# Two-layer transformer with spatial gating, latent attention, memory attention and gated FFN

A Trainium2 kernel in Tile, and a series of changes to it. Each change is traced through the code, then its result is given.

The kernel keeps the residual stream feature-major in `self.x` and streams every large weight through `chunk`, which loads it on the Sync queue and splits it into a rounded high part and a remainder, so that `mm_fm` and `mm_tm` accumulate three partial products in PSUM. `start` prepares memory keys and values, `layer_a` applies spatial gating and memory attention, `layer_b` applies causal latent attention with rotary parts plus memory attention, and `ffn` follows each layer with a three-tap convolution and a gated product. Side work is threaded between weight chunks through `hooks`, called at fixed chunk numbers inside `gemm_fm` and `gemm_tm`. The pools `cp`, `wp` and `ap` and eight PSUM banks stay open throughout, while `mk`, `st`, `la`, `lb`, `lt`, `lp`, `ff` and `fin` open and close with their phases. Semaphores come from the recorded reads and writes of tiles, and tiles of one tag share that tag's slots in the order of their first writes.

## The inputs

The reference program's inputs, by name, type and shape:

~~~text
x: float32 [1, 256, 2048]
mem: float32 [1, 256, 2048]
positions: int32 [1, 256]
g_mix: float32 [2, 2048]
g_ffn: float32 [2, 2048]
g_final: float32 [2048]
w_in_a: float32 [1, 2048, 3584]
g_v: float32 [1, 1536]
w_sp: float32 [1, 12, 128, 128]
b_sp: float32 [1, 12, 128]
g_kv: float32 [2048]
w_kv_a: float32 [2048, 576]
g_kv_lat: float32 [512]
w_in_b: float32 [1, 2048, 1024]
g_q_lat: float32 [1, 512]
w_uq: float32 [1, 512, 2304]
w_uk: float32 [1, 512, 12, 128]
w_uv: float32 [1, 512, 12, 128]
g_mem: float32 [2, 2048]
w_mem_kv: float32 [2, 2048, 1024]
w_out: float32 [2, 2048, 2048]
w_ffn_up: float32 [2, 2048, 11264]
conv_w: float32 [2, 3, 11264]
conv_b: float32 [2, 11264]
w_ffn_down: float32 [2, 5632, 2048]
~~~

## The kernel

This version passes the check below.

~~~python
import math
from contextlib import ExitStack
import concourse.bass as bass
import concourse.tile as tile
from concourse import mybir
from concourse.masks import make_identity
F32 = mybir.dt.float32
F32R = mybir.dt.float32r
I32 = mybir.dt.int32
BF16 = mybir.dt.bfloat16
AF = mybir.ActivationFunctionType
ALU = mybir.AluOpType
AX = mybir.AxisListType
P = 128
D = 2048
S = 256
NB = D // P
GH = 12
GW = GH * 128
MH = 4
MW = 512
FF = 5632
FB = FF // P
QR = 512
KR = 512
ROPE = 64
HALF = ROPE // 2
THETA = 10000.0
EPS = 1e-6
FF_GROUPS = (4, 4, 3)
def exact_pieces(value, bits, count):
    pieces, rest = [], value
    for _ in range(count):
        e = math.floor(math.log2(rest)) if rest > 0 else 0
        q = 2.0 ** (e - bits + 1)
        p = math.floor(rest / q) * q
        pieces.append(p)
        rest -= p
        if rest <= 0:
            break
    return pieces
def two_pi_pieces(scale, bits, count):
    from fractions import Fraction
    digits = Fraction(
        "6.283185307179586476925286766559005768394338798750211641949889184615632812572417997256069650684234136"
    ) * Fraction(scale)
    out = []
    rest = digits
    for _ in range(count):
        e = 0
        while Fraction(2) ** (e + 1) <= rest:
            e += 1
        while Fraction(2) ** e > rest:
            e -= 1
        q = Fraction(2) ** (e - bits + 1)
        p = (rest // q) * q
        out.append(float(p))
        rest -= p
    return out
class Kernel:
    def __init__(self, ctx, tc, t, out):
        self.tc, self.nc, self.t, self.out = tc, tc.nc, t, out
        self.ctx = ctx
        self.n = 0
        pool = lambda name, bufs=1, **k: ctx.enter_context(tc.tile_pool(name=name, bufs=bufs, **k))
        self.cp = pool("cp")
        self.wp = pool("wp")
        self.ap = pool("ap")
        self.ps = pool("ps", 8, space=bass.MemoryType.PSUM)
    def uid(self, s):
        self.n += 1
        return f"{s}_{self.n}"
    def psum(self, dt=F32):
        return self.ps.tile([P, 512], dt, tag="ps", name=self.uid("ps"))
    def tmp(self, pool, shape, tag, bufs=2, dt=F32):
        return pool.tile(shape, dt, tag=tag, name=self.uid(tag), bufs=bufs)
    def chunk(self, src, nk, ncol, gains=None, twice=False, heads=None):
        nc, n = self.nc, nk * ncol
        raw = self.wp.tile([P, 1024], F32, tag="raw", name=self.uid("raw"), bufs=5)
        hi = self.wp.tile([P, 1024], F32R, tag="whi", name=self.uid("whi"), bufs=3)
        lo = self.wp.tile([P, 1024], F32R, tag="wlo", name=self.uid("wlo"), bufs=3)
        view = lambda x: x[:, :n].rearrange("p (k c) -> p k c", k=nk)
        nc.sync.dma_start(out=view(raw), in_=src)
        if twice:
            both = lambda x: x.rearrange("p (k o c) -> p k o c", o=2, c=ncol)
            for k in range(nk):
                s = slice(k * ncol, (k + 1) * ncol)
                for o in range(2):
                    h = both(hi)[:, k, o, :]
                    nc.scalar.activation(h, raw[:, s], AF.Copy, scale=gains[k])
                    nc.vector.scalar_tensor_tensor(both(lo)[:, k, o, :], raw[:, s], gains[k], h.bitcast(F32), ALU.mult, ALU.subtract)
            return tuple(x.rearrange("p (k c) -> p k c", k=nk) for x in (hi, lo))
        if heads is not None:
            s = view(raw).rearrange("p k (h c) -> p k h c", h=2)
            for c0, c1 in ((0, heads), (heads, ncol // 2)):
                o = lambda x: view(x)[:, :, 2 * c0 : 2 * c1].rearrange("p k (h c) -> p k h c", h=2)
                nc.scalar.activation(o(hi), s[:, :, :, c0:c1], AF.Copy)
                nc.vector.tensor_tensor(o(lo), s[:, :, :, c0:c1], o(hi).bitcast(F32), ALU.subtract)
            return view(hi), view(lo)
        if gains is None:
            nc.scalar.activation(hi[:, :n], raw[:, :n], AF.Copy)
            nc.vector.tensor_tensor(lo[:, :n], raw[:, :n], hi[:, :n].bitcast(F32), ALU.subtract)
        else:
            for k in range(nk):
                s = slice(k * ncol, (k + 1) * ncol)
                nc.scalar.activation(hi[:, s], raw[:, s], AF.Copy, scale=gains[k])
                nc.vector.scalar_tensor_tensor(
                    lo[:, s], raw[:, s], gains[k], hi[:, s].bitcast(F32), ALU.mult, ALU.subtract
                )
        return view(hi), view(lo)
    def rows(self, w, c0, ncol):
        v = w.rearrange("(k p) c -> p k c", p=P)
        return lambda k, nk: v[:, k : k + nk, c0 : c0 + ncol]
    def mm_fm(self, acc, wh, wl, x, first, last):
        mm = self.nc.tensor.matmul
        if last:
            mm(acc[:, S:], wl, x[:, :S], start=False, stop=False)
            mm(acc[:, :], wh, x, start=first, stop=True)
        else:
            mm(acc[:, :], wh, x, start=first, stop=False)
            mm(acc[:, S:], wl, x[:, :S], start=False, stop=False)
    def gemm_fm(self, src, kbs, nblk, rhs, evict, nk=2, gain=None, hooks={}):
        accs = [self.psum() for _ in range(nblk)]
        for c in range(0, len(kbs), nk):
            g = None if gain is None else [gain(kbs[c + i]) for i in range(nk)]
            hi, lo = self.chunk(src(kbs[c], nk), nk, nblk * P, g)
            for b in range(nblk):
                cols = slice(b * P, (b + 1) * P)
                for i in range(nk):
                    kk = c + i
                    self.mm_fm(accs[b], hi[:, i, cols], lo[:, i, cols], rhs(kbs[kk]), kk == 0, kk == len(kbs) - 1)
            for f in hooks.get(c // nk, ()):
                f()
        for b in range(nblk):
            evict(b, accs[b])
    def mm_tm(self, acc, x, tb, wh, wl, first, last):
        mm = self.nc.tensor.matmul
        xh, xl = x[:, tb * P : (tb + 1) * P], x[:, S + tb * P : S + (tb + 1) * P]
        mm(acc, xh, wh, start=first, stop=False)
        mm(acc, xh, wl, start=False, stop=False)
        mm(acc, xl, wh, start=False, stop=last)
    def gemm_tm(self, src, nkb, ncol, lhs, evict, nk=2, gain=None, hooks={}):
        accs = [self.psum() for _ in range(2)]
        for c in range(0, nkb, nk):
            g = None if gain is None else [gain(c + i) for i in range(nk)]
            hi, lo = self.chunk(src(c, nk), nk, ncol, g)
            for tb in range(2):
                for i in range(nk):
                    k = c + i
                    self.mm_tm(accs[tb][:, :ncol], lhs(k), tb, hi[:, i, :], lo[:, i, :], k == 0, k == nkb - 1)
            for f in hooks.get(c // nk, ()):
                f()
        for tb in range(2):
            evict(tb, accs[tb])
    def join(self, acc, out=None):
        cr = self.tmp(self.cp, [P, S], "cr", 2)
        self.nc.scalar.activation(cr, acc[:, S:], AF.Copy)
        o = self.tmp(self.cp, [P, S], "js", 2) if out is None else out
        self.nc.vector.tensor_tensor(o, acc[:, :S], cr, ALU.add)
        return o
    def split(self, hl, x):
        nc = self.nc
        nc.scalar.activation(hl[:, :S], x, AF.Copy)
        nc.vector.tensor_tensor(hl[:, S:], x, hl[:, :S].bitcast(F32), ALU.subtract)
    def split_gain(self, hl, x, g):
        nc = self.nc
        nc.scalar.activation(hl[:, :S], x, AF.Copy, scale=g)
        nc.vector.scalar_tensor_tensor(hl[:, S:], x, g, hl[:, :S].bitcast(F32), ALU.mult, ALU.subtract)
    def rstd(self, out, sums, n, pool, tag):
        nc = self.nc
        shape = list(out.shape)
        v = self.tmp(pool, shape, tag + "v", 1)
        r = self.tmp(pool, shape, tag + "r", 1)
        q = self.tmp(pool, shape, tag + "q", 1)
        nc.vector.tensor_scalar(v, sums, 1.0 / n, EPS, ALU.mult, ALU.add)
        nc.scalar.activation(r, v, AF.Sqrt)
        nc.vector.reciprocal(r, r)
        nc.vector.tensor_tensor(q, r, r, ALU.mult)
        nc.vector.scalar_tensor_tensor(q, q, -0.5, v, ALU.mult, ALU.mult)
        nc.vector.scalar_tensor_tensor(out, q, 1.5, r, ALU.add, ALU.mult)
    def rstd_bc(self, out, ssum, n):
        acc = self.psum()
        self.nc.tensor.matmul(acc[:, :S], self.ones, ssum, start=True, stop=True)
        self.rstd(out, acc[:, :S], n, self.cp, "rb")
    def square_add(self, ssum, x, first, pool):
        nc = self.nc
        if first:
            nc.gpsimd.tensor_tensor(ssum, x, x, ALU.mult)
        else:
            q = self.tmp(pool, [P, S], "sq", 2)
            nc.gpsimd.tensor_tensor(q, x, x, ALU.mult)
            nc.gpsimd.tensor_tensor(ssum, ssum, q, ALU.add)
    def constants(self):
        nc, cp = self.nc, self.cp
        self.ident = cp.tile([P, P], F32, name="ident")
        make_identity(nc, self.ident)
        self.ones = cp.tile([P, P], F32, name="ones")
        nc.vector.memset(self.ones, 1.0)
        self.gT = cp.tile([P, 148], F32, name="gT")
        self.cT = cp.tile([P, 2, 4, FB * 2], F32, name="cT")
        self.g = {}
        self.ng = 0
    def masks(self):
        nc, cp = self.nc, self.cp
        self.keep = cp.tile([P, P], F32, name="keep")
        nc.gpsimd.memset(self.keep, 1.0)
        nc.gpsimd.affine_select(
            out=self.keep, in_=self.keep, compare_op=ALU.is_ge, fill=0.0, base=0, pattern=[[1, P]], channel_multiplier=-1
        )
        i4 = self.ident.rearrange("p (h a d) -> p h a d", h=2, a=2)
        self.swap = cp.tile([P, P], F32, name="swap")
        s4 = self.swap.rearrange("p (h a d) -> p h a d", h=2, a=2)
        for a in range(2):
            nc.gpsimd.tensor_copy(s4[:, :, a, :], i4[:, :, 1 - a, :])
        self.identb = cp.tile([P, P], BF16, name="identb")
        nc.vector.tensor_copy(self.identb, self.ident)
        self.maskb = cp.tile([P, P], BF16, name="maskb")
        m = self.gp.tile([P, P], F32, name="mask")
        nc.gpsimd.memset(m, 0.0)
        nc.gpsimd.affine_select(
            out=m, in_=m, compare_op=ALU.is_ge, fill=-1e30, base=0, pattern=[[-1, P]], channel_multiplier=1
        )
        nc.vector.tensor_copy(self.maskb, m)
    def gains(self, names):
        nc, t = self.nc, self.t
        raw = self.tmp(self.gp, [P, P], "graw", 2)
        r = 0
        for name in names:
            src = t[name] if len(t[name].shape) == 1 else t[name].rearrange("l d -> (l d)")
            src = src.rearrange("(k p) -> k p", p=P)
            n = src.shape[0]
            nc.sync.dma_start(out=raw[r : r + n, :], in_=src)
            self.g[name] = self.ng + r
            r += n
        acc = self.psum()
        nc.tensor.transpose(acc[:, :r], raw[:r, :], self.ident[:r, :r])
        nc.vector.tensor_copy(self.gT[:, self.ng : self.ng + r], acc[:, :r])
        self.ng += r
    def conv_consts(self, l):
        nc, t = self.nc, self.t
        nf = 2 * FB
        acc = self.psum()
        for j in range(4):
            cr = self.tmp(self.gp, [nf, P], "craw", 4)
            src = t["conv_w"][l, j] if j < 3 else t["conv_b"][l]
            nc.sync.dma_start(out=cr, in_=src.rearrange("(k p) -> k p", p=P))
            nc.tensor.transpose(acc[:, j * nf : (j + 1) * nf], cr, self.ident[:nf, :nf])
        nc.vector.tensor_copy(self.cT[:, l], acc[:, : 4 * nf].rearrange("p (j k) -> p j k", j=4))
    def gain(self, name, k):
        c = self.g[name] + k
        return self.gT[:, c : c + 1]
    def rope_angles(self, rt):
        nc, t = self.nc, self.t
        pi = rt.tile([2, P], I32, name="pos_i")
        nc.sync.dma_start(out=pi, in_=t["positions"].rearrange("b (a p) -> (b a) p", p=P))
        pf = rt.tile([2, P], F32, name="pos_f")
        nc.vector.tensor_copy(pf, pi)
        acc = self.psum()
        nc.tensor.transpose(acc[:, 0:2], pf, self.ident[:2, :2])
        pos = rt.tile([P, 2], F32, name="pos")
        nc.vector.tensor_copy(pos, acc[:, 0:2])
        inv = rt.tile([P, HALF], F32, name="inv")
        for i, v in enumerate(INV_FREQ):
            nc.gpsimd.memset(inv[:, i : i + 1], v)
        ang = rt.tile([P, 2, HALF], F32, name="ang")
        for a in range(2):
            nc.vector.tensor_scalar(ang[:, a, :], inv, pos[:, a : a + 1], None, ALU.mult)
        k = rt.tile([P, 2, HALF], F32, name="turns")
        magic = 12582912.0
        for scale, pieces in ((4096.0, two_pi_pieces(4096, 7, 9)), (1.0, two_pi_pieces(1, 10, 5))):
            nc.vector.tensor_scalar(k, ang, 1.0 / (2 * math.pi * scale), magic, ALU.mult, ALU.add)
            nc.vector.tensor_scalar(k, k, magic, None, ALU.subtract)
            for p in pieces:
                nc.vector.scalar_tensor_tensor(ang, k, -p, ang, ALU.mult, ALU.add)
        nc.vector.tensor_scalar(ang, ang, 3.1415925, -3.1415925, ALU.min, ALU.max)
        cos = rt.tile([P, 2, 4, HALF], F32, name="cos")
        sin = rt.tile([P, 2, 4, HALF], F32, name="sin")
        nc.scalar.activation(sin[:, :, 1, :], ang, AF.Sin)
        nc.scalar.activation(k, ang, AF.Sin, scale=0.5)
        nc.vector.tensor_tensor(k, k, k, ALU.mult)
        for j in range(4):
            nc.vector.tensor_scalar(cos[:, :, j, :], k, -2.0, 1.0, ALU.mult, ALU.add)
            if j != 1:
                nc.vector.tensor_scalar(sin[:, :, j, :], sin[:, :, 1, :], 1.0 if j == 3 else -1.0, None, ALU.mult)
        self.rope = cos, sin
    def rope_tables(self):
        nc, cp = self.nc, self.cp
        self.cosT = cp.tile([P, S], F32, name="cosT")
        self.sinT = cp.tile([P, S], F32, name="sinT")
        acc = self.psum()
        for i, x in enumerate(self.rope):
            for a in range(2):
                nc.tensor.transpose(acc[:, i * S + a * P : i * S + (a + 1) * P], x[:, a].rearrange("p j d -> p (j d)"), self.ident)
        nc.vector.tensor_copy(self.cosT, acc[:, :S])
        nc.vector.tensor_copy(self.sinT, acc[:, S:])
    def token_load(self, src, tok, h):
        c = slice(h * 512, (h + 1) * 512)
        for tb in range(2):
            self.nc.sync.dma_start(out=tok[tb][:, c], in_=src[tb * P : (tb + 1) * P, c])
    def token_transpose(self, tok, h, put):
        for k in range(4 * h, 4 * h + 4, 2):
            acc = self.psum()
            for i in range(2):
                for tb in range(2):
                    self.nc.tensor.transpose(
                        acc[:, i * S + tb * P : i * S + (tb + 1) * P], tok[tb][:, (k + i) * P : (k + i + 1) * P], self.ident
                    )
            put(k, acc)
    def token_rstd(self, tok, pool, rt):
        nc = self.nc
        sums = self.tmp(pool, [P, 2], "sums", 1)
        for tb in range(2):
            part = self.tmp(pool, [P, 4], "part", 2)
            for j in range(4):
                junk = self.tmp(pool, [P, 512], "junk", 2)
                nc.scalar.activation(junk, tok[tb][:, j * 512 : (j + 1) * 512], AF.Square, accum_out=part[:, j : j + 1])
            nc.vector.tensor_reduce(sums[:, tb : tb + 1], part, AX.X, ALU.add)
        self.rstd(rt, sums, D, self.cp, "rt")
    def spread(self, out, r):
        nc = self.nc
        acc = self.psum()
        for tb in range(2):
            dg = self.tmp(self.cp, [P, P], "diag", 2)
            nc.vector.tensor_scalar(dg, self.ident, r[:, tb : tb + 1], None, ALU.mult)
            nc.tensor.matmul(acc[:, tb * P : (tb + 1) * P], self.ones, dg, start=True, stop=True)
        nc.scalar.activation(out, acc[:, :S], AF.Copy)
    def start(self):
        nc, t, tc = self.nc, self.t, self.tc
        self.x = self.ap.tile([P, NB, S], F32, name="xT")
        self.xhl = self.ap.tile([P, NB, 512], F32R, tag="xhl", name=self.uid("xhl"))
        mhl = self.ap.tile([P, NB, 512], F32R, tag="big", name=self.uid("memhl"))
        self.kT = [pool.tile([P, MH, S], F32, name=self.uid("kT")) for pool in (self.mk, self.cp)]
        self.mv = [pool.tile([P, 2, MW], F32, name=self.uid("mv")) for pool in (self.mk, self.cp)]
        self.rt = self.cp.tile([P, 2], F32, name="rt0")
        self.rb = self.tmp(self.cp, [P, S], "rbc", 2)
        with tc.tile_pool(name="st", bufs=1) as st:
            self.gp = st
            mtok = [st.tile([P, D], F32, name=f"mtok{tb}") for tb in range(2)]
            xtok = [st.tile([P, D], F32, name=f"xtok{tb}") for tb in range(2)]
            mrt = st.tile([P, 2], F32, name="mrt")
            mrb = st.tile([P, S], F32, name="mrb")
            def put_mem(k, acc):
                a = acc.rearrange("p (k s) -> p k s", k=2)
                hi = mhl[:, k : k + 2, :S]
                nc.scalar.activation(hi, a, AF.Copy)
                nc.vector.tensor_tensor(mhl[:, k : k + 2, S:], a, hi.bitcast(F32), ALU.subtract)
            def put_x(k, acc):
                for i in range(2):
                    self.split_gain(self.xhl[:, k + i, :], acc[:, i * S : (i + 1) * S], self.gain("g_mix", k + i))
                nc.scalar.activation(self.x[:, k : k + 2, :], acc.rearrange("p (k s) -> p k s", k=2), AF.Copy)
            def mem_piece(h):
                return lambda: (self.token_load(t["mem"][0], mtok, h), self.token_transpose(mtok, h, put_mem))
            load = lambda h: lambda: self.token_load(t["x"][0], xtok, h)
            trans = lambda h: lambda: self.token_transpose(xtok, h, put_x)
            self.token_load(t["mem"][0], mtok, 0)
            self.gains(("g_mem",))
            self.token_transpose(mtok, 0, put_mem)
            hooks = [
                {
                    0: [mem_piece(1)], 2: [mem_piece(2)], 4: [mem_piece(3)],
                    5: [lambda: self.token_rstd(mtok, st, mrt), lambda: self.gains(("g_mix", "g_ffn", "g_final", "g_kv"))],
                    6: [self.masks],
                    7: [lambda: self.spread(mrb, mrt)],
                },
                {
                    0: [load(0), load(1)], 1: [load(2), load(3)], 3: [trans(0)], 5: [trans(1)],
                    6: [lambda: self.gains(("g_v", "g_kv_lat", "g_q_lat"))],
                },
                {0: [trans(2)], 2: [trans(3)], 4: [lambda: self.token_rstd(xtok, st, self.rt)]},
                {1: [lambda: self.spread(self.rb, self.rt)], 2: [lambda: self.conv_consts(0)], 4: [lambda: self.conv_consts(1)]},
            ]
            for l in range(2):
                w = t["w_mem_kv"][l]
                kT, v = self.kT[l], self.mv[l]
                def ek(b, acc):
                    nc.gpsimd.tensor_tensor(kT[:, b, :], self.join(acc), mrb, ALU.mult)
                def ev(tb, acc):
                    nc.scalar.activation(v[:, tb, :], acc, AF.Copy, scale=mrt[:, tb : tb + 1])
                m = lambda k: mhl[:, k, :]
                g = lambda k: self.gain("g_mem", l * NB + k)
                self.gemm_fm(self.rows(w, 0, MW), list(range(NB)), MH, m, ek, gain=g, hooks=hooks[2 * l])
                self.gemm_tm(self.rows(w, MW, MW), NB, MW, m, ev, gain=g, hooks=hooks[2 * l + 1])
    def memory_scores(self, l, h, q, pool):
        nc = self.nc
        acc = self.psum()
        for sb in range(2):
            nc.tensor.matmul(
                acc[:, sb * S : (sb + 1) * S], q[:, sb * P : (sb + 1) * P], self.kT[l][:, h, :], start=True, stop=True
            )
        scale = 128 ** -0.5
        a3 = acc.rearrange("p (a m) -> p a m", a=2)
        mx = self.tmp(pool, [P, 2], "mx", 4)
        nc.vector.tensor_reduce(mx, a3, AX.X, ALU.max)
        nc.vector.tensor_scalar(mx, mx, -scale, None, ALU.mult)
        p = self.tmp(pool, [P, 2, S], "mp", 2)
        den = self.tmp(pool, [P, 2], "den", 4)
        for sb in range(2):
            nc.scalar.activation(
                p[:, sb, :], a3[:, sb, :], AF.Exp, bias=mx[:, sb : sb + 1], scale=scale, accum_out=den[:, sb : sb + 1]
            )
        nc.vector.reciprocal(den, den)
        for sb in range(2):
            nc.vector.tensor_scalar(p[:, sb, :], p[:, sb, :], den[:, sb : sb + 1], None, ALU.mult)
        return p
    def memory_turn(self, p, pool, bufs=2):
        nc = self.nc
        acc = self.psum()
        for mb in range(2):
            for sb in range(2):
                nc.tensor.transpose(
                    acc[:, mb * S + sb * P : mb * S + (sb + 1) * P], p[:, sb, mb * P : (mb + 1) * P], self.ident
                )
        pT = self.tmp(pool, [P, 512], "pT", bufs)
        nc.scalar.activation(pT, acc, AF.Copy)
        return pT
    def memory_out(self, l, h, pT, hl):
        nc, v = self.nc, self.mv[l]
        o = self.psum()
        for mb in range(2):
            nc.tensor.matmul(o[:, :S], v[:, mb, h * P : (h + 1) * P], pT[:, mb * S : (mb + 1) * S], start=mb == 0, stop=mb == 1)
        self.split(hl[:, GH + h, :], o[:, :S])
    def add_residual(self, j, acc):
        nc, x = self.nc, self.x
        nc.vector.tensor_tensor(x[:, j, :], acc[:, :S], x[:, j, :], ALU.add)
        nc.vector.tensor_tensor(x[:, j, :], acc[:, S:], x[:, j, :], ALU.add)
    def new_hl(self):
        self.xhl = self.ap.tile([P, NB, 512], F32R, tag="xhl", name=self.uid("xhl"))
        self.ssum = self.tmp(self.cp, [P, S], "ssum", 2)
    def next_operand(self, j, gain):
        x = self.x[:, j, :]
        if gain is None:
            self.split(self.xhl[:, j, :], x)
        else:
            self.split_gain(self.xhl[:, j, :], x, gain)
        self.square_add(self.ssum, x, j == 0, self.cp)
    def w_out(self, l, hl, order):
        self.new_hl()
        def group(g):
            def evict(b, acc):
                self.add_residual(4 * g + b, acc)
                self.next_operand(4 * g + b, self.gain("g_ffn", l * NB + 4 * g + b))
            self.gemm_fm(self.rows(self.t["w_out"][l], g * 512, 512), order, 4, lambda k: hl[:, k, :], evict)
        for g in range(4):
            group(g)
    def ffn(self, l, after, later=lambda j: None):
        nc, t = self.nc, self.t
        rb = self.tmp(self.cp, [P, S], "rbc", 2)
        xhl, ssum = self.xhl, self.ssum
        first = {1: [lambda: self.rstd_bc(rb, ssum, D)]}
        up, down = t["w_ffn_up"][l], t["w_ffn_down"][l]
        with self.tc.tile_pool(name=self.uid("ff"), bufs=1) as fp:
            g0 = 0
            for part, ng in enumerate(FF_GROUPS):
                h = self.ap.tile([P, NB, 512], F32R, tag="big", name=self.uid("h"))
                def conv(b, acc):
                    a = self.tmp(fp, [P, S], "a", 2)
                    nc.gpsimd.tensor_tensor(a, self.join(acc), rb, ALU.mult)
                    c = self.tmp(fp, [P, S], "c", 3)
                    w = lambda j: self.cT[:, l, j, b : b + 1]
                    nc.scalar.activation(c, a, AF.Identity, scale=w(2), bias=w(3))
                    nc.vector.scalar_tensor_tensor(c[:, 1:], a[:, : S - 1], w(1), c[:, 1:], ALU.mult, ALU.add)
                    nc.vector.scalar_tensor_tensor(c[:, 2:], a[:, : S - 2], w(0), c[:, 2:], ALU.mult, ALU.add)
                    return c
                for g in range(g0, g0 + ng):
                    gate = self.tmp(fp, [P, 4, S], "gate", 2)
                    def eg(b, acc):
                        c = conv(4 * g + b, acc)
                        nc.scalar.activation(gate[:, b, :], c, AF.Silu)
                    def ev(b, acc):
                        c = conv(FB + 4 * g + b, acc)
                        hv = self.tmp(fp, [P, S], "hv", 2)
                        nc.vector.tensor_tensor(hv, gate[:, b, :], c, ALU.mult)
                        self.split(h[:, 4 * (g - g0) + b, :], hv)
                    ks = list(range(NB))
                    self.gemm_fm(self.rows(up, g * 512, 512), ks, 4, lambda k: xhl[:, k, :], eg, hooks=first if g == 0 else {})
                    self.gemm_fm(self.rows(up, FF + g * 512, 512), ks, 4, lambda k: xhl[:, k, :], ev)
                last = part == len(FF_GROUPS) - 1
                if last:
                    self.new_hl() if after is not None else None
                for j in range(4):
                    def ed(b, acc):
                        self.add_residual(4 * j + b, acc)
                        if last:
                            (self.next_operand if after is None else after)(4 * j + b)
                    dn = down[g0 * 512 : (g0 + ng) * 512]
                    hooks = {1 + b: [lambda b=b: later(4 * j - 4 + b)] for b in range(4)} if last and j > 0 else {}
                    self.gemm_fm(self.rows(dn, j * 512, 512), list(range(4 * ng)), 4, lambda k: h[:, k, :], ed, hooks=hooks)
                if last:
                    for b in range(4):
                        later(12 + b)
                g0 += ng
    def layer_a(self):
        nc, t, tc = self.nc, self.t, self.tc
        w, xhl, rt, rb = t["w_in_a"][0], self.xhl, self.rt, self.rb
        x = lambda k: xhl[:, k, :]
        ks = list(range(NB))
        with ExitStack() as ctx:
            la = ctx.enter_context(tc.tile_pool(name="la", bufs=1))
            vn = la.tile([P, 2, GW], F32, name="vn")
            vs = la.tile([P, 2, 3], F32, name="vs")
            zhooks = ({2: [lambda: self.rope_angles(la)]}, {4: [self.rope_tables]}, {})
            for c in range(3):
                def evz(tb, acc):
                    cols = slice(c * 512, (c + 1) * 512)
                    nc.scalar.activation(vn[:, tb, cols], acc, AF.Gelu, scale=rt[:, tb : tb + 1])
                    junk = self.tmp(la, [P, 512], "junk", 1)
                    nc.scalar.activation(junk, vn[:, tb, cols], AF.Square, accum_out=vs[:, tb, c : c + 1])
                self.gemm_tm(self.rows(w, GW + c * 512, 512), NB, 512, x, evz, hooks=zhooks[c])
            vt = la.tile([P, 2], F32, name="vt")
            vr = la.tile([P, 2], F32, name="vr")
            nc.vector.tensor_reduce(vt, vs, AX.X, ALU.add)
            self.rstd(vr, vt, GW, self.cp, "rt")
            for tb in range(2):
                nc.vector.tensor_scalar(vn[:, tb, :], vn[:, tb, :], vr[:, tb : tb + 1], None, ALU.mult)
            qm = la.tile([P, MH, S], F32, name="qm")
            wT = la.tile([P, GH, P], F32, name="wT")
            bb = la.tile([P, GH, P], F32, name="bb")
            def spatial_weights():
                nc.sync.dma_start(out=bb, in_=t["b_sp"][0].rearrange("(o g) t -> o g t", o=1).to_broadcast([P, GH, P]))
                for g in range(0, GH, 4):
                    raw = self.wp.tile([P, 1024], F32, tag="raw", name=self.uid("raw"), bufs=5)
                    rv = raw[:, :512].rearrange("p (g s) -> p g s", g=4)
                    nc.sync.dma_start(out=rv, in_=t["w_sp"][0, g : g + 4].rearrange("g t s -> t g s"))
                    acc = self.psum()
                    for i in range(4):
                        nc.tensor.transpose(acc[:, i * P : (i + 1) * P], rv[:, i, :], self.ident)
                    for i in range(4):
                        nc.vector.tensor_tensor(wT[:, g + i, :], acc[:, i * P : (i + 1) * P], self.keep, ALU.mult)
            def gates(g0):
                for g in range(g0, g0 + 3):
                    acc = self.psum()
                    cols = slice(g * P, (g + 1) * P)
                    for n in range(2):
                        nc.tensor.matmul(acc[:, n * P : (n + 1) * P], vn[:, n, cols], wT[:, g, :], start=True, stop=True)
                    for n in range(2):
                        nc.vector.scalar_tensor_tensor(
                            vn[:, n, cols], acc[:, n * P : (n + 1) * P], self.gain("g_v", g), bb[:, g, :], ALU.mult, ALU.add
                        )
            def eq(b, acc):
                nc.gpsimd.tensor_tensor(qm[:, b, :], self.join(acc), rb, ALU.mult)
            hooks = {1: [spatial_weights], **{4 + i: [lambda i=i: gates(3 * i)] for i in range(4)}}
            self.gemm_fm(self.rows(w, 2 * GW, MW), ks, MH, x, eq, hooks=hooks)
            hl = self.ap.tile([P, NB, 512], F32R, tag="big", name=self.uid("mainhl"))
            p = {}
            def scores(h):
                p[h] = self.memory_scores(0, h, qm[:, h, :], la)
            def turn(h):
                p[h] = self.memory_turn(p[h], la)
            for c in range(3):
                def eu(b, acc):
                    g = 4 * c + b
                    s = self.join(acc)
                    nc.gpsimd.tensor_tensor(s, s, rb, ALU.mult)
                    u = self.tmp(la, [P, S], "u", 2)
                    nc.scalar.activation(u, s, AF.Gelu)
                    u3 = u.rearrange("p (n t) -> p n t", n=2)
                    nc.vector.tensor_tensor(u3, u3, vn[:, :, g * P : (g + 1) * P], ALU.mult)
                    self.split(hl[:, g, :], u)
                hooks = {}
                if c < 2:
                    h = 2 * c
                    hooks = {
                        2: [lambda h=h: scores(h)],
                        3: [lambda h=h: scores(h + 1)],
                        5: [lambda h=h: turn(h), lambda h=h: turn(h + 1)],
                        6: [lambda h=h: self.memory_out(0, h, p[h], hl)],
                        7: [lambda h=h: self.memory_out(0, h + 1, p[h + 1], hl)],
                    }
                self.gemm_fm(self.rows(w, c * 512, 512), ks, 4, x, eu, hooks=hooks)
            self.w_out(0, hl, [12, 13, 14, 15] + list(range(12)))
    def layer_b(self):
        nc, t, tc = self.nc, self.t, self.tc
        xhl, ssum = self.xhl, self.ssum
        rb = self.tmp(self.cp, [P, S], "rbc", 2)
        w, wkv = t["w_in_b"][0], t["w_kv_a"]
        gm = lambda k: self.gain("g_mix", NB + k)
        gk = lambda k: self.gain("g_kv", k)
        ks = list(range(NB))
        x = lambda k: xhl[:, k, :]
        mm, tt = nc.tensor.matmul, nc.vector.tensor_tensor
        with tc.tile_pool(name="lb", bufs=1) as lb:
            ctx = ExitStack()
            qhl = lb.tile([P, 4, 512], F32R, name="qhl")
            chl = lb.tile([P, 4, 512], F32R, name="chl")
            krT = lb.tile([P, S], F32, name="krT")
            qm = lb.tile([P, MH, S], F32, name="qm1")
            lt = ctx.enter_context(tc.tile_pool(name="lt", bufs=1))
            def latent(name):
                lat = lt.tile([P, 4, S], F32, name=name)
                sums = lt.tile([P, S], F32, name=name + "s")
                def evict(b, acc):
                    nc.gpsimd.tensor_tensor(lat[:, b, :], self.join(acc), rb, ALU.mult)
                    self.square_add(sums, lat[:, b, :], b == 0, self.cp)
                def finish(dst, n, gain):
                    r = self.tmp(lt, [P, S], "lr", 2)
                    self.rstd_bc(r, sums, n)
                    for b in range(4):
                        tt(lat[:, b, :], lat[:, b, :], r, ALU.mult)
                        self.split_gain(dst[:, b, :], lat[:, b, :], self.gain(gain, b))
                return evict, finish
            def rotate(dst, a):
                acc = self.psum()
                mm(acc[:, :S], self.swap, a, start=True, stop=True)
                m = self.tmp(lb, [P, S], "rm", 2)
                nc.gpsimd.tensor_tensor(m, a, self.cosT, ALU.mult)
                tt(dst, acc[:, :S], self.sinT, ALU.mult)
                nc.gpsimd.tensor_tensor(dst, dst, m, ALU.add)
            ek, fk = latent("ck")
            self.gemm_fm(self.rows(wkv, 0, KR), ks, 4, x, ek, gain=gk, hooks={1: [lambda: self.rstd_bc(rb, ssum, D)]})
            eq, fq = latent("ql")
            self.gemm_fm(self.rows(w, 0, QR), ks, 4, x, eq, gain=gm, hooks={4: [lambda: fk(chl, KR, "g_kv_lat")]})
            kr = lt.tile([P, S], F32, name="kr")
            acc = self.psum()
            for c in range(0, NB, 8):
                h, l = self.chunk(self.rows(wkv, KR, ROPE)(c, 8), 8, ROPE, [gk(c + i) for i in range(8)], twice=True)
                for i in range(8):
                    k = c + i
                    self.mm_fm(acc, h[:, i, :], l[:, i, :], x(k), k == 0, k == NB - 1)
            nc.gpsimd.tensor_tensor(kr, self.join(acc), rb, ALU.mult)
            def em(b, acc):
                nc.gpsimd.tensor_tensor(qm[:, b, :], self.join(acc), rb, ALU.mult)
            hooks = {2: [lambda: rotate(krT, kr)], 5: [lambda: fq(qhl, QR, "g_q_lat")]}
            self.gemm_fm(self.rows(w, QR, MW), ks, MH, x, em, gain=gm, hooks=hooks)
            hl = self.ap.tile([P, NB, 512], F32R, tag="big", name=self.uid("mainhl"))
            scratch = self.ap.tile([P, NB * 512], F32, tag="xhl", name="scratch")
            v = scratch[:, : 2 * GW].rearrange("p (a c) -> p a c", a=2)
            wuv = t["w_uv"][0].rearrange("r h v -> r (h v)")
            def values(c):
                def ev(tb, acc):
                    nc.scalar.activation(v[:, tb, c * 512 : (c + 1) * 512], acc, AF.Copy)
                self.gemm_tm(self.rows(wuv, c * 512, 512), 4, 512, lambda k: chl[:, k, :], ev)
            values(0)
            ctx.close()
            lp = ctx.enter_context(tc.tile_pool(name="lp", bufs=1))
            wuq = t["w_uq"][0]
            wuk = t["w_uk"][0].rearrange("r h n -> r (h n)")
            HD = 128 + ROPE
            scale = HD ** -0.5
            qn, qr, kn, pa, pm = {}, {}, {}, {}, {}
            def queries(pr):
                accs = [self.psum() for _ in range(3)]
                src = self.rows(wuq, pr * 2 * HD, 2 * HD)
                for c in range(0, 4, 2):
                    hi, lo = self.chunk(src(c, 2), 2, 2 * HD, heads=128)
                    for i in range(2):
                        k = c + i
                        for j, a in enumerate(accs):
                            cols = slice(j * P, (j + 1) * P)
                            self.mm_fm(a, hi[:, i, cols], lo[:, i, cols], qhl[:, k, :], k == 0, k == 3)
                qn[pr] = self.tmp(lp, [P, 3, S], "qn", 2)
                for j in (2, 0, 1):
                    self.join(accs[j], qn[pr][:, j, :])
            def keys(pr):
                kn[pr] = self.tmp(lp, [P, 2, S], "kn", 2)
                def ev(b, acc):
                    self.join(acc, kn[pr][:, b, :])
                self.gemm_fm(self.rows(wuk, pr * 256, 256), list(range(4)), 2, lambda k: chl[:, k, :], ev, nk=4)
            def rotary(pr):
                qr[pr] = self.tmp(lp, [P, S], "qr", 2)
                rotate(qr[pr], qn[pr][:, 2, :])
            def scores(h):
                pr, j = divmod(h, 2)
                rows = slice(j * ROPE, (j + 1) * ROPE)
                sc = self.psum()
                for qb in range(2):
                    n = P * (qb + 1)
                    o = sc[:, qb * P : qb * P + n]
                    q = slice(qb * P, (qb + 1) * P)
                    mm(o, qn[pr][:, j, q], kn[pr][:, j, :n], start=True, stop=False)
                    mm(o[:, qb * P :], self.identb, self.maskb, start=False, stop=False)
                    mm(o, qr[pr][rows, q], krT[rows, :n], start=False, stop=True)
                mx = self.tmp(lp, [P, 2], "mx", 4)
                den = self.tmp(lp, [P, 2], "den", 4)
                p = self.tmp(lp, [P, 3 * P], "p", 4)
                part = (slice(0, P), slice(P, 3 * P))
                for qb in range(2):
                    nc.vector.tensor_reduce(mx[:, qb : qb + 1], sc[:, part[qb]], AX.X, ALU.max)
                nc.vector.tensor_scalar(mx, mx, -scale, None, ALU.mult)
                for qb in range(2):
                    nc.scalar.activation(
                        p[:, part[qb]], sc[:, part[qb]], AF.Exp, bias=mx[:, qb : qb + 1], scale=scale, accum_out=den[:, qb : qb + 1]
                    )
                nc.vector.reciprocal(den, den)
                for qb in range(2):
                    nc.vector.tensor_scalar(p[:, part[qb]], p[:, part[qb]], den[:, qb : qb + 1], None, ALU.mult)
                pa[h] = p
            def turn(h):
                p = pa.pop(h)
                acc = self.psum()
                for i in range(3):
                    nc.tensor.transpose(acc[:, i * P : (i + 1) * P], p[:, i * P : (i + 1) * P], self.ident)
                pT = self.tmp(lp, [P, 512], "pT", 3)
                nc.scalar.activation(pT[:, : 3 * P], acc[:, : 3 * P], AF.Copy)
                pa[h] = pT
            def attend(h):
                pT = pa.pop(h)
                o = self.psum()
                cols = slice(h * P, (h + 1) * P)
                mm(o[:, :P], v[:, 0, cols], pT[:, :P], start=True, stop=True)
                mm(o[:, P:S], v[:, 0, cols], pT[:, P:S], start=True, stop=False)
                mm(o[:, P:S], v[:, 1, cols], pT[:, S : S + P], start=False, stop=True)
                self.split(hl[:, h, :], o[:, :S])
            def mscores(h):
                pm[h] = self.memory_scores(1, h, qm[:, h, :], lp)
            def mturn(h):
                pm[h] = self.memory_turn(pm[h], lp, 3)
            def mout(h):
                self.memory_out(1, h, pm.pop(h), hl)
            n = GH // 2
            for i in range(n + 2):
                if i < n:
                    queries(i)
                if 1 <= i <= n:
                    rotary(i - 1)
                if i >= 2:
                    turn(2 * i - 4)
                if i < 2:
                    values(i + 1)
                if i < n:
                    keys(i)
                elif i == n:
                    mscores(0)
                    mscores(1)
                else:
                    mscores(2)
                    mscores(3)
                if i >= 2:
                    turn(2 * i - 3)
                if 1 <= i <= n:
                    scores(2 * i - 2)
                    scores(2 * i - 1)
                if i >= 2:
                    attend(2 * i - 4)
                    attend(2 * i - 3)
                if i == n:
                    mturn(0)
                    mturn(1)
                    mout(0)
                    mout(1)
            mturn(2)
            mturn(3)
            mout(2)
            mout(3)
            ctx.close()
            self.w_out(1, hl, list(range(NB)))
    def run(self):
        nc, tc, t = self.nc, self.tc, self.t
        self.constants()
        with tc.tile_pool(name="mk", bufs=1) as self.mk:
            self.start()
            self.layer_a()
        self.ffn(0, lambda j: self.next_operand(j, None))
        self.layer_b()
        with tc.tile_pool(name="fin", bufs=1) as fin:
            y = [fin.tile([P, D], F32, name=f"y{tb}") for tb in range(2)]
            sums = fin.tile([P, S + 2], F32, name="fsum")
            ssum = sums[:, :S]
            xg = {}
            def final(j):
                x = self.x[:, j, :]
                if j < NB - 4:
                    self.square_add(ssum, x, j == 0, self.cp)
                else:
                    sq = self.tmp(fin, [P, S], "fsq", 4)
                    nc.scalar.activation(sq, x, AF.Square)
                    nc.vector.tensor_tensor(ssum, ssum, sq, ALU.add)
                xg[j] = self.tmp(fin, [P, S], "xg", 5)
                nc.scalar.activation(xg[j], x, AF.Copy, scale=self.gain("g_final", j))
            def turn(j):
                acc = self.psum()
                for tb in range(2):
                    nc.tensor.transpose(acc[:, tb * P : (tb + 1) * P], xg[j][:, tb * P : (tb + 1) * P], self.ident)
                for tb in range(2):
                    nc.scalar.activation(y[tb][:, j * P : (j + 1) * P], acc[:, tb * P : (tb + 1) * P], AF.Copy)
                if j == NB - 5:
                    nc.scalar.activation(sums[:, S:], self.ones[:, 0:2], AF.Sqrt)
            self.ffn(1, final, turn)
            rt = fin.tile([P, 2], F32, name="frt")
            acc = self.psum()
            for tb in range(2):
                nc.tensor.matmul(acc[:, 2 * tb : 2 * tb + 2], ssum[:, tb * P : (tb + 1) * P], self.ones[:, 0:2], start=True, stop=True)
            self.rstd(rt, acc[:, 0:4].rearrange("p (a b) -> p a b", b=2)[:, :, 0], D, self.cp, "rt")
            for tb in range(2):
                for h in range(4):
                    c = slice(h * 512, (h + 1) * 512)
                    if h < 2:
                        nc.vector.tensor_scalar(y[tb][:, c], y[tb][:, c], rt[:, tb : tb + 1], None, ALU.mult)
                    else:
                        nc.scalar.activation(y[tb][:, c], y[tb][:, c], AF.Copy, scale=rt[:, tb : tb + 1])
                for h in (0, 2, 1, 3):
                    c = slice(h * 512, (h + 1) * 512)
                    nc.sync.dma_start(out=self.out[0, tb * P : (tb + 1) * P, c], in_=y[tb][:, c])
INV_FREQ = [float(1.0 / (THETA ** (2.0 * i / ROPE))) for i in range(HALF)]
_INS = [
    "x", "mem", "positions", "g_mix", "g_ffn", "g_final", "w_in_a", "g_v", "w_sp", "b_sp", "g_kv", "w_kv_a", "g_kv_lat",
    "w_in_b", "g_q_lat", "w_uq", "w_uk", "w_uv", "g_mem", "w_mem_kv", "w_out", "w_ffn_up", "conv_w", "conv_b", "w_ffn_down",
]
def kernel(**inputs):
    import numpy as np
    import concourse.bacc as bacc
    from concourse.bass_utils import run_bass_kernel_spmd
    nc = bacc.Bacc("TRN2", target_bir_lowering=False, num_devices=1)
    arrays, t = {}, {}
    for name in _INS:
        a = np.ascontiguousarray(inputs[name])
        arrays[f"in_{name}"] = a
        t[name] = nc.dram_tensor(f"in_{name}", a.shape, mybir.dt.from_np(a.dtype), kind="ExternalInput").ap()
    out = nc.dram_tensor("out_y", (1, S, D), F32, kind="ExternalOutput").ap()
    with tile.TileContext(nc, schedule_with_timeline_sim=True) as tc, ExitStack() as ctx:
        Kernel(ctx, tc, t, out).run()
    r = run_bass_kernel_spmd(nc, [arrays], core_ids=[0])
    return r.results[0]["out_y"]
~~~

## The check

Each version is built for the chip and then run in the instruction-level simulator with its race detector on. The run must end, and the outputs must be finite and agree with the reference within bounds. A version can fail by a data race (a PSUM bank conflict among them), a semaphore race, a deadlock, NaN or inf, wrong values, a read of memory that it has not written, or a refusal by the build. The simulator fills memory that was never written with NaN and refuses most reads of bytes that still belong to an earlier tile. Tile gives a tile its slot at its first write; tiles of one tag take their slots in the order in which the code first writes them, while other ready work may be reordered; a deadlock over slots is found when the kernel is built.

## Change 1, to the kernel above

~~~diff
--- before.py
+++ after.py
@@ -168,7 +168,7 @@
         nc.vector.scalar_tensor_tensor(hl[:, S:], x, g, hl[:, :S].bitcast(F32), ALU.mult, ALU.subtract)
     def rstd(self, out, sums, n, pool, tag):
         nc = self.nc
-        shape = list(out.shape)
+        shape = list(sums.shape)
         v = self.tmp(pool, shape, tag + "v", 1)
         r = self.tmp(pool, shape, tag + "r", 1)
         q = self.tmp(pool, shape, tag + "q", 1)
@@ -176,12 +176,19 @@
         nc.scalar.activation(r, v, AF.Sqrt)
         nc.vector.reciprocal(r, r)
         nc.vector.tensor_tensor(q, r, r, ALU.mult)
-        nc.vector.scalar_tensor_tensor(q, q, -0.5, v, ALU.mult, ALU.mult)
-        nc.vector.scalar_tensor_tensor(out, q, 1.5, r, ALU.add, ALU.mult)
+        nc.vector.tensor_tensor(q, q, v, ALU.mult)
+        nc.vector.tensor_scalar(q, q, -0.5, 1.5, ALU.mult, ALU.add)
+        nc.vector.tensor_tensor(out, r, q, ALU.mult)
     def rstd_bc(self, out, ssum, n):
         acc = self.psum()
         self.nc.tensor.matmul(acc[:, :S], self.ones, ssum, start=True, stop=True)
         self.rstd(out, acc[:, :S], n, self.cp, "rb")
+    def rstd_tok(self, out, ssum, n):
+        acc = self.psum()
+        for tb in range(2):
+            self.nc.tensor.matmul(acc[:, 2 * tb : 2 * tb + 2], ssum[:, tb * P : (tb + 1) * P], self.ones[:, 0:2], start=True, stop=True)
+        a = acc[:, 0:4].rearrange("p (a b) -> p a b", b=2)[:, :, 0]
+        self.rstd(out, a, n, self.cp, "rt")
     def square_add(self, ssum, x, first, pool):
         nc = self.nc
         if first:
@@ -400,7 +407,7 @@
             )
         nc.vector.reciprocal(den, den)
         for sb in range(2):
-            nc.vector.tensor_scalar(p[:, sb, :], p[:, sb, :], den[:, sb : sb + 1], None, ALU.mult)
+            nc.gpsimd.tensor_scalar(p[:, sb, :], p[:, sb, :], den[:, sb : sb + 1], None, ALU.mult)
         return p
     def memory_turn(self, p, pool, bufs=2):
         nc = self.nc
@@ -682,7 +689,7 @@
                     )
                 nc.vector.reciprocal(den, den)
                 for qb in range(2):
-                    nc.vector.tensor_scalar(p[:, part[qb]], p[:, part[qb]], den[:, qb : qb + 1], None, ALU.mult)
+                    nc.gpsimd.tensor_scalar(p[:, part[qb]], p[:, part[qb]], den[:, qb : qb + 1], None, ALU.mult)
                 pa[h] = p
             def turn(h):
                 p = pa.pop(h)
@@ -710,10 +717,11 @@
             for i in range(n + 2):
                 if i < n:
                     queries(i)
+                if i >= 2:
+                    turn(2 * i - 4)
+                    turn(2 * i - 3)
                 if 1 <= i <= n:
                     rotary(i - 1)
-                if i >= 2:
-                    turn(2 * i - 4)
                 if i < 2:
                     values(i + 1)
                 if i < n:
@@ -725,13 +733,11 @@
                     mscores(2)
                     mscores(3)
                 if i >= 2:
-                    turn(2 * i - 3)
+                    attend(2 * i - 4)
+                    attend(2 * i - 3)
                 if 1 <= i <= n:
                     scores(2 * i - 2)
                     scores(2 * i - 1)
-                if i >= 2:
-                    attend(2 * i - 4)
-                    attend(2 * i - 3)
                 if i == n:
                     mturn(0)
                     mturn(1)
@@ -753,17 +759,11 @@
         self.layer_b()
         with tc.tile_pool(name="fin", bufs=1) as fin:
             y = [fin.tile([P, D], F32, name=f"y{tb}") for tb in range(2)]
-            sums = fin.tile([P, S + 2], F32, name="fsum")
-            ssum = sums[:, :S]
+            ssum = fin.tile([P, S], F32, name="fsum")
             xg = {}
             def final(j):
                 x = self.x[:, j, :]
-                if j < NB - 4:
-                    self.square_add(ssum, x, j == 0, self.cp)
-                else:
-                    sq = self.tmp(fin, [P, S], "fsq", 4)
-                    nc.scalar.activation(sq, x, AF.Square)
-                    nc.vector.tensor_tensor(ssum, ssum, sq, ALU.add)
+                self.square_add(ssum, x, j == 0, self.cp)
                 xg[j] = self.tmp(fin, [P, S], "xg", 5)
                 nc.scalar.activation(xg[j], x, AF.Copy, scale=self.gain("g_final", j))
             def turn(j):
@@ -772,23 +772,16 @@
                     nc.tensor.transpose(acc[:, tb * P : (tb + 1) * P], xg[j][:, tb * P : (tb + 1) * P], self.ident)
                 for tb in range(2):
                     nc.scalar.activation(y[tb][:, j * P : (j + 1) * P], acc[:, tb * P : (tb + 1) * P], AF.Copy)
-                if j == NB - 5:
-                    nc.scalar.activation(sums[:, S:], self.ones[:, 0:2], AF.Sqrt)
             self.ffn(1, final, turn)
             rt = fin.tile([P, 2], F32, name="frt")
-            acc = self.psum()
+            self.rstd_tok(rt, ssum, D)
             for tb in range(2):
-                nc.tensor.matmul(acc[:, 2 * tb : 2 * tb + 2], ssum[:, tb * P : (tb + 1) * P], self.ones[:, 0:2], start=True, stop=True)
-            self.rstd(rt, acc[:, 0:4].rearrange("p (a b) -> p a b", b=2)[:, :, 0], D, self.cp, "rt")
-            for tb in range(2):
-                for h in range(4):
-                    c = slice(h * 512, (h + 1) * 512)
-                    if h < 2:
+                for h in range(2):
+                    c = slice(h * 1024, (h + 1) * 1024)
+                    if h == 0:
                         nc.vector.tensor_scalar(y[tb][:, c], y[tb][:, c], rt[:, tb : tb + 1], None, ALU.mult)
                     else:
                         nc.scalar.activation(y[tb][:, c], y[tb][:, c], AF.Copy, scale=rt[:, tb : tb + 1])
-                for h in (0, 2, 1, 3):
-                    c = slice(h * 512, (h + 1) * 512)
                     nc.sync.dma_start(out=self.out[0, tb * P : (tb + 1) * P, c], in_=y[tb][:, c])
 INV_FREQ = [float(1.0 / (THETA ** (2.0 * i / ROPE))) for i in range(HALF)]
 _INS = [
~~~

This rewrites `rstd`, adds `rstd_tok`, moves softmax scaling to GpSimd, groups each pair of `turn` and `attend` calls in `layer_b`, and simplifies the final norm and output. Two things are to be checked: whether the new order gives every `p` and `pT` tile a slot without waiting on a later reader, and whether `rstd`, with temporaries shaped from `sums`, still yields the reciprocal root for every caller.

`scores(h)` fills a `p` tile from four slots, and `turn(h)` reads it afterwards. `scores(0)` and `scores(1)` run at i=1, `turn(0)` and `turn(1)` at i=2, and the fifth `p`, which takes the first slot again, is written at i=3. `pT` has three slots. Trip i fills two in `turn(2 * i - 4)` and `turn(2 * i - 3)`, and its two `attend` calls read both. At i=6 the `mturn` pair follows those reads, and its `mout` calls precede the next `turn`. Tile n of the tag reuses the slot of tile n-3, always from a pair already read, so no write waits on a later reader.

`sums` and `out` are both `[P, 2]` for the token callers and both `[P, S]` in `rstd_bc`, so the temporaries keep their sizes. With r = 1/sqrt(v), the new lines form r·r·v, then 1.5 − 0.5·r·r·v, then r times that, which is the same Newton step. The scaling moved to GpSimd touches only `p` and `den`, both in SBUF. Each half of `y` is scaled before its `dma_start` reads it.

Verdict: it passes the check.

Result: the version passed the check.

## Change 2, on top of change 1

~~~diff
--- before.py
+++ after.py
@@ -364,13 +364,12 @@
             self.token_transpose(mtok, 0, put_mem)
             hooks = [
                 {
-                    0: [mem_piece(1)], 2: [mem_piece(2)], 4: [mem_piece(3)],
-                    5: [lambda: self.token_rstd(mtok, st, mrt), lambda: self.gains(("g_mix", "g_ffn", "g_final", "g_kv"))],
-                    6: [self.masks],
-                    7: [lambda: self.spread(mrb, mrt)],
+                    0: [mem_piece(1)], 2: [mem_piece(2)], 4: [mem_piece(3)], 5: [self.masks],
+                    6: [lambda: self.token_rstd(mtok, st, mrt)],
+                    7: [lambda: self.gains(("g_mix", "g_ffn", "g_final", "g_kv"))],
                 },
                 {
-                    0: [load(0), load(1)], 1: [load(2), load(3)], 3: [trans(0)], 5: [trans(1)],
+                    0: [load(0), load(1)], 1: [lambda: self.spread(mrb, mrt), load(2), load(3)], 3: [trans(0)], 5: [trans(1)],
                     6: [lambda: self.gains(("g_v", "g_kv_lat", "g_q_lat"))],
                 },
                 {0: [trans(2)], 2: [trans(3)], 4: [lambda: self.token_rstd(xtok, st, self.rt)]},
@@ -409,7 +408,7 @@
         for sb in range(2):
             nc.gpsimd.tensor_scalar(p[:, sb, :], p[:, sb, :], den[:, sb : sb + 1], None, ALU.mult)
         return p
-    def memory_turn(self, p, pool, bufs=2):
+    def memory_turn(self, p, pool):
         nc = self.nc
         acc = self.psum()
         for mb in range(2):
@@ -417,7 +416,7 @@
                 nc.tensor.transpose(
                     acc[:, mb * S + sb * P : mb * S + (sb + 1) * P], p[:, sb, mb * P : (mb + 1) * P], self.ident
                 )
-        pT = self.tmp(pool, [P, 512], "pT", bufs)
+        pT = self.tmp(pool, [P, 512], "pT", 2)
         nc.scalar.activation(pT, acc, AF.Copy)
         return pT
     def memory_out(self, l, h, pT, hl):
@@ -710,7 +709,7 @@
             def mscores(h):
                 pm[h] = self.memory_scores(1, h, qm[:, h, :], lp)
             def mturn(h):
-                pm[h] = self.memory_turn(pm[h], lp, 3)
+                pm[h] = self.memory_turn(pm[h], lp)
             def mout(h):
                 self.memory_out(1, h, pm.pop(h), hl)
             n = GH // 2
~~~

This reorders the hooks in `start`, moving `spread(mrb, mrt)` into the first `gemm_tm`, and makes `memory_turn` always request two `pT` slots. Two things are to be checked: whether the `pT` requests of `turn` and `memory_turn` in `lp` agree on a slot count that serves both, and whether `mrb` is written before `ek` of the first `gemm_fm` reads it.

In `lp`, `turn` requests `self.tmp(lp, [P, 512], "pT", 3)`. Its first call is `turn(0)` at i=2, and by the end of the turns at i=6 ten requests have named three slots. At i=6 `mturn(0)` calls `self.memory_turn(pm[h], lp)`, which now requests the same tag in the same pool with 2. Tiles of one tag share one set of `bufs` slots, so `pT` in `lp` cannot own both three and two. The build stops at that request in `memory_turn`. In `la` every `pT` request says 2, so `layer_a` passes this point.

`mrb` is written only by `spread(mrb, mrt)`, now hook 1 of the first `gemm_tm`. `ek` of the first `gemm_fm` multiplies by `mrb` in its evictions, before that `gemm_tm` begins, so it reads a tile that nothing has written yet. This is a second fault. The unwritten read is a matter for scheduling or for the simulator, which come after recording, whereas the slot counts clash while `layer_b` is still recording instructions, so the clash is met first.

Verdict: the build refuses it.

Result: the version was refused by the build.

~~~text
AssertionError: In a pool, same tags must have the same bufs, align_bytes and offset, but bufs 2 != 3 or align_bytes 32 != 32 or offset None != None for pT
  line 741, in layer_b: mturn(0)
  line 712, in mturn: pm[h] = self.memory_turn(pm[h], lp)
  line 419, in memory_turn: pT = self.tmp(pool, [P, 512], "pT", 2)
  line 76, in tmp: return pool.tile(shape, dt, tag=tag, name=self.uid(tag), bufs=bufs)
~~~

## Change 3, to the kernel above

~~~diff
--- before.py
+++ after.py
@@ -475,13 +475,13 @@
                     self.gemm_fm(self.rows(up, g * 512, 512), ks, 4, lambda k: xhl[:, k, :], eg, hooks=first if g == 0 else {})
                     self.gemm_fm(self.rows(up, FF + g * 512, 512), ks, 4, lambda k: xhl[:, k, :], ev)
                 last = part == len(FF_GROUPS) - 1
-                if last:
-                    self.new_hl() if after is not None else None
+                if last and l == 0:
+                    self.new_hl()
                 for j in range(4):
                     def ed(b, acc):
                         self.add_residual(4 * j + b, acc)
                         if last:
-                            (self.next_operand if after is None else after)(4 * j + b)
+                            after(4 * j + b)
                     dn = down[g0 * 512 : (g0 + ng) * 512]
                     hooks = {1 + b: [lambda b=b: later(4 * j - 4 + b)] for b in range(4)} if last and j > 0 else {}
                     self.gemm_fm(self.rows(dn, j * 512, 512), list(range(4 * ng)), 4, lambda k: h[:, k, :], ed, hooks=hooks)
@@ -753,8 +753,7 @@
         self.layer_b()
         with tc.tile_pool(name="fin", bufs=1) as fin:
             y = [fin.tile([P, D], F32, name=f"y{tb}") for tb in range(2)]
-            sums = fin.tile([P, S + 2], F32, name="fsum")
-            ssum = sums[:, :S]
+            ssum = fin.tile([P, S], F32, name="fsum")
             xg = {}
             def final(j):
                 x = self.x[:, j, :]
@@ -772,8 +771,6 @@
                     nc.tensor.transpose(acc[:, tb * P : (tb + 1) * P], xg[j][:, tb * P : (tb + 1) * P], self.ident)
                 for tb in range(2):
                     nc.scalar.activation(y[tb][:, j * P : (j + 1) * P], acc[:, tb * P : (tb + 1) * P], AF.Copy)
-                if j == NB - 5:
-                    nc.scalar.activation(sums[:, S:], self.ones[:, 0:2], AF.Sqrt)
             self.ffn(1, final, turn)
             rt = fin.tile([P, 2], F32, name="frt")
             acc = self.psum()
~~~

This calls `new_hl` in `ffn` only for layer 0, calls `after` unconditionally, narrows `fsum` to `S` columns, and drops the early `Sqrt` activation in the final `turn`. Two things are to be checked: whether nothing in the second `ffn` or after it needs a fresh `self.xhl` or `self.ssum`, and whether every remaining use of `fsum` stays within the `S` columns that `final` writes.

`ffn` takes `xhl, ssum = self.xhl, self.ssum` on entry, and its up projections and `rstd_bc` use those locals. In layer 0 the guard still calls `new_hl`, and `next_operand` fills the new tiles, which `layer_b` reads. In layer 1 `after` is `final`, which touches `self.x`, `xg` and the `ssum` of `fin`, and `turn` touches `xg`, `self.ident` and `y`. None of these reads `self.xhl` or `self.ssum`, so no fresh pair is needed. Both calls in `run` pass a callable as `after`, so calling it directly is safe.

`fsum` now has 256 columns. `square_add` with `j == 0` writes all of them, the later blocks add to all of them, and the two closing matmuls read `ssum[:, tb * P : (tb + 1) * P]`, columns 0 to 255. The dropped `Sqrt` wrote only columns 256 and 257, which nothing read. The Trainium skill, "ScalarE: Activation LUTs", says that a compiler pass puts a table load before each activation that needs one, so the `Sqrt` in `rstd` keeps its table.

Verdict: it passes the check.

Result: the version passed the check.

## Change 4, on top of change 1

~~~diff
--- before.py
+++ after.py
@@ -222,7 +222,7 @@
         self.identb = cp.tile([P, P], BF16, name="identb")
         nc.vector.tensor_copy(self.identb, self.ident)
         self.maskb = cp.tile([P, P], BF16, name="maskb")
-        m = self.gp.tile([P, P], F32, name="mask")
+        m = cp.tile([P, P], F32, name="mask")
         nc.gpsimd.memset(m, 0.0)
         nc.gpsimd.affine_select(
             out=m, in_=m, compare_op=ALU.is_ge, fill=-1e30, base=0, pattern=[[-1, P]], channel_multiplier=1
~~~

This allocates the temporary `mask` tile in `masks` from the kernel-long pool `cp` instead of the pool `st`. Two things are to be checked: whether `cp`, holding `mask` for the whole kernel, leaves enough SBUF for every later set of open pools, `la` included, and whether `maskb` is copied from the finished `mask` before `scores` uses it.

The Trainium skill, "SBUF — State Buffer", gives about 208 KiB usable per partition. `wp` holds 5 + 3 + 3 tiles of 4 KiB, 44 KiB; `ap` holds 16 + 32 + 32 = 80 KiB; `mk` holds 8 KiB. `cp` with `mask` comes to about 30.5 KiB: 8 for one `kT` and `mv`, 15 for `[P, S]` tiles, and the rest for constants, gains, `cT`, `diag` and 512 bytes of `mask`. About 45.5 KiB remain. `la` needs 44: `vn` 12, `wT` and `bb` 12, `qm` 4, `mp` 4, `pT` 4, `junk` 2, `u` 2, and 4 for rotary and small tiles. `st` needs about 40. After `mk` closes about 53.5 KiB are free, against 51.25 for `lb` with `lp` and about 37 for `fin` with `ff`. Every set fits.

In `masks`, GpSimd runs `memset` and `affine_select` on `m`, and `nc.vector.tensor_copy(self.maskb, m)` reads it; the recorded accesses order the copy after both. Of these two tiles `scores` reads only `self.maskb`, in `layer_b`, behind that copy's write.

Verdict: it passes the check.

Result: the version passed the check.

## Change 5, on top of change 4

~~~diff
--- before.py
+++ after.py
@@ -409,7 +409,7 @@
         for sb in range(2):
             nc.gpsimd.tensor_scalar(p[:, sb, :], p[:, sb, :], den[:, sb : sb + 1], None, ALU.mult)
         return p
-    def memory_turn(self, p, pool, bufs=2):
+    def memory_turn(self, p, pool):
         nc = self.nc
         acc = self.psum()
         for mb in range(2):
@@ -417,7 +417,7 @@
                 nc.tensor.transpose(
                     acc[:, mb * S + sb * P : mb * S + (sb + 1) * P], p[:, sb, mb * P : (mb + 1) * P], self.ident
                 )
-        pT = self.tmp(pool, [P, 512], "pT", bufs)
+        pT = self.tmp(pool, [P, 512], "pT", 3)
         nc.scalar.activation(pT, acc, AF.Copy)
         return pT
     def memory_out(self, l, h, pT, hl):
@@ -510,7 +510,7 @@
                 def evz(tb, acc):
                     cols = slice(c * 512, (c + 1) * 512)
                     nc.scalar.activation(vn[:, tb, cols], acc, AF.Gelu, scale=rt[:, tb : tb + 1])
-                    junk = self.tmp(la, [P, 512], "junk", 1)
+                    junk = self.tmp(la, [P, 512], "junk", 2)
                     nc.scalar.activation(junk, vn[:, tb, cols], AF.Square, accum_out=vs[:, tb, c : c + 1])
                 self.gemm_tm(self.rows(w, GW + c * 512, 512), NB, 512, x, evz, hooks=zhooks[c])
             vt = la.tile([P, 2], F32, name="vt")
@@ -710,7 +710,7 @@
             def mscores(h):
                 pm[h] = self.memory_scores(1, h, qm[:, h, :], lp)
             def mturn(h):
-                pm[h] = self.memory_turn(pm[h], lp, 3)
+                pm[h] = self.memory_turn(pm[h], lp)
             def mout(h):
                 self.memory_out(1, h, pm.pop(h), hl)
             n = GH // 2
~~~

This makes `memory_turn` always request three `pT` slots, drops its `bufs` argument, and gives `junk` in `layer_a` two slots instead of one. Two things are to be checked: whether every `pT` in `lp` keeps its slot until `attend` or `memory_out` has read it, and whether `la`, with the added `pT` and `junk` slots, fits in SBUF beside `cp`, `wp`, `ap` and `mk`.

In `lp`, `turn` and `memory_turn` both request `pT` with three slots, so the tag has one count. Each trip from i=2 fills two tiles in `turn`, and its `attend` calls read both before another pair is written. The `mturn` pairs are read the same way by `mout`. A tile takes the slot of the third one before it, which has been read by then, so this place holds.

`layer_a` passes `la` to `memory_turn`, so the third slot is charged there too. `la` held `vn` 12 KiB, `wT` and `bb` 12, `qm` 4, `mp` 4, `pT` 4, `junk` 2, `u` 2, and 4 of rotary and small tiles, 44 in all. Another `[P, 512]` slot for `pT` and one for `junk` add 2 KiB each, giving 48. The Trainium skill, "SBUF — State Buffer", leaves about 208 KiB usable; `wp` takes 44, `ap` 80, `mk` 8 and `cp`, with `mask`, about 30.5. About 45.5 KiB remain for 48, so `la` cannot be placed.

Verdict: the build refuses it.

Result: the version was refused by the build.

~~~text
ValueError: Not enough space for pool "la" with 48 kb per partition, max_allocated=0 in MemoryType.SB. There was 45.375 kb per partition left
  Pool allocated at kernel.py:505
  line 802, in kernel: with tile.TileContext(nc, schedule_with_timeline_sim=True) as tc, ExitStack() as ctx:
~~~

## Change 6, on top of change 1

~~~diff
--- before.py
+++ after.py
@@ -710,7 +710,7 @@
             def mscores(h):
                 pm[h] = self.memory_scores(1, h, qm[:, h, :], lp)
             def mturn(h):
-                pm[h] = self.memory_turn(pm[h], lp, 3)
+                pm[h] = self.memory_turn(pm[h], lp)
             def mout(h):
                 self.memory_out(1, h, pm.pop(h), hl)
             n = GH // 2
~~~

This drops the argument 3 from the `memory_turn` call in `mturn`, so that call requests `pT` in `lp` with the default of two slots while `turn` requests three. Two things are to be checked: whether the differing `bufs` values for the one tag `pT` in `lp` are accepted and applied consistently, and whether both `pT` tiles of each `mturn` pair hold their slots until `mout` reads them.

`turn` in `layer_b` requests `self.tmp(lp, [P, 512], "pT", 3)`, first for head 0 at i=2. `mturn` passes the same pool `lp` to `memory_turn`, whose signature is `def memory_turn(self, p, pool, bufs=2)`, and that value goes straight into `pT = self.tmp(pool, [P, 512], "pT", bufs)`. By the end of the turns at i=6, heads 0 to 9 have made ten requests with 3, and `mturn(0)` then asks for the same tag with 2. Tiles of one tag in one pool share a single set of `bufs` slots, so the tag cannot be sized both ways. In `la` the only requests come from `memory_turn`, all with 2, so `layer_a` meets no clash.

The pair `mturn(0)`, `mturn(1)` precedes `mout(0)`, `mout(1)`, so two tiles are live together, a number that either count would cover. That question is never reached: the request in `mturn(0)` contradicts the count already fixed for `pT`, and the build refuses the kernel there.

Verdict: the build refuses it.

Result: the version was refused by the build.

~~~text
AssertionError: In a pool, same tags must have the same bufs, align_bytes and offset, but bufs 2 != 3 or align_bytes 32 != 32 or offset None != None for pT
  line 742, in layer_b: mturn(0)
  line 713, in mturn: pm[h] = self.memory_turn(pm[h], lp)
  line 420, in memory_turn: pT = self.tmp(pool, [P, 512], "pT", bufs)
  line 76, in tmp: return pool.tile(shape, dt, tag=tag, name=self.uid(tag), bufs=bufs)
~~~
